# A change to a kernel

A Trainium2 kernel in raw Bass. Each change is traced through the code before it is run; then its result is given, and at the end why.

## The inputs

From the reference program:

~~~python
D_MODEL = 1024
BATCH = 1
SEQ = 512
DEPTH = 2
N_MIXERS = 4
EXPAND = 2
D_INNER = EXPAND * D_MODEL
EPS = 1e-6
SSD_HEAD_DIM = 64
SSD_HEADS = D_INNER // SSD_HEAD_DIM
SSD_GROUPS = 8
SSD_HPG = SSD_HEADS // SSD_GROUPS
SSD_STATE = 128
SSD_CONV = 5
SSD_CHUNK = 128
SSD_CONV_DIM = D_INNER + 2 * SSD_GROUPS * SSD_STATE
SSD_PROJ = D_INNER + SSD_CONV_DIM + 2 * SSD_HEADS
GLA_HEADS = 4
GLA_DK = D_MODEL // 2 // GLA_HEADS
GLA_DV = D_INNER // GLA_HEADS
GLA_RANK = 16
GLA_NORMALIZER = 16.0
GLA_CHUNK = 64
GLA_QK = GLA_HEADS * GLA_DK
GLA_PROJ = 2 * GLA_QK + 2 * D_INNER + 2 * GLA_RANK
HY_ORDER = 2
HY_SHORT = 3
HY_EMB = 33
HY_BANDS = (HY_EMB - 1) // 2
HY_FFN = 64
HY_INNER = 2
HY_FAST_PCT = 0.3
HY_SLOW_PCT = 1.5
HY_TARGET = 1e-2
HY_PROJ = (HY_ORDER + 2) * D_INNER
HY_FILT = 2 * HY_ORDER * D_INNER
ML_HEADS = 4
ML_DH = D_INNER // ML_HEADS
ML_DK = ML_DH // 2
ML_CONV = 5
ML_CHUNK = 64
ML_PROJ = 3 * D_INNER + 4 * ML_HEADS
DEPTH_2 = 1
CONV_CH = D_MODEL // 2
def setup_inputs(seed=0):
    out = dict(first_inputs(seed))
    for name, value in second_inputs(seed + 1).items():
        if name != "x":
            out[name + "_2"] = value
    return out
def setup_inputs(seed=0):
    import zlib
    import numpy as np
    out = dict(_drawn_inputs(seed))
    spreads = {}
    factors = {'ssd_d': 5.594,
     'ssd_gnorm': 3.005,
     'gla_norm': 3.199,
     'gla_b_gate': 8.0,
     'gla_onorm': 6.421,
     'norm_mix_g_2': 6.617,
     'conv_b_2': 4.364,
     'conv_ln_g_2': 7.59,
     'conv_ln_b_2': 8.0,
     'q_norm_g_2': 8.0,
     'kv_norm_g_2': 8.0,
     'norm_xattn_g_2': 8.0,
     'norm_mem_g_2': 8.0,
     'norm_mlp_g_2': 10.12,
     'final_norm_g_2': 7.969}
    for name, (base, spread) in spreads.items():
        noise = np.random.default_rng([zlib.crc32(name.encode()), seed]).standard_normal(out[name].shape)
        drawn = base * np.exp(spread * noise) if base else spread * noise
        out[name] = jnp.asarray(drawn.astype(out[name].dtype))
    for name, factor in factors.items():
        out[name] = (out[name] * factor).astype(out[name].dtype)
    return out
~~~

## The kernel

This version passes the check below. Parts that the changes do not touch are left out, as marked.

~~~python
from concourse import mybir
from contextlib import ExitStack
F32 = mybir.dt.float32
F32R = mybir.dt.float32r
I32 = mybir.dt.int32
ACT = mybir.ActivationFunctionType
ALU = mybir.AluOpType
AX = mybir.AxisListType
P = 128
T = 512
NT = T // P
D = 1024
KT = D // P
# ... lines 14 to 16 left out
SG = 8
SH = 32
HPG = SH // SG
HD = 64
GW = SI // SG
GH = 4
# ... lines 23 to 47 left out
def mm3(pe, out, lh, ll, rh, rl, first, last, skip=False):
# ... lines 49 to 55 left out
def add_units(c, views, tiles, m=P):
    first = len(c.units)
    for v in views:
# ... lines 59 to 62 left out
        c.tiles_before.append(c.tiles_before[-1] + tiles)
# ... lines 64 to 69 left out
    cut = [w[:, n % WS, 0:kt * cols].rearrange("p (k m) -> p k m", k=kt) for w in (c.w_hi, c.w_lo)]
# ... lines 71 to 96 left out
def free_value(c, t):
    return c.bank_free[t % SB], t // SB + 1
# ... lines 99 to 116 left out
def refine_rstd(dve, done, n, r, tmp, sums, width, eps=EPS):
    dve.tensor_scalar(tmp, sums, -0.5 / width, -0.5 * eps, ALU.mult, ALU.add).then_inc(done, 1)
# ... lines 119 to 123 left out
    dve.scalar_tensor_tensor(out=r, in0=tmp, scalar=1.5, in1=r, op0=ALU.add, op1=ALU.mult).then_inc(done, 1)
    dve.wait_ge(done, n + 4)
def square_tile(c, act, m, final, gain=None):
    n = c.squared
    c.squared += 1
    act.wait_ge(*final)
# ... lines 130 to 135 left out
def add_squares(c, pool, accs=None, tiles=KT):
    accs = accs or [c.sumsq]
    for m in range(tiles):
        for acc in accs:
# ... lines 140 to 144 left out
            else:
                pool.wait_ge(c.square_added, n)
                pool.tensor_tensor(acc[:, :], acc[:, :], c.sq[:, n % 2, :], ALU.add).then_inc(c.square_added, 1)
class NextNorm:
    def __init__(self, c, gain, sums=1):
# ... lines 150 to 152 left out
        self.ones = c.norms_summed
        self.squares = c.squares_ahead + KT * sums
# ... lines 155 to 159 left out
def scale_tile(c, act, nx, m, final):
    act.wait_ge(*final)
    act.activation(c.uh[:, m, :], c.h[:, m, :], ACT.Copy, scale=nx.gain(m)).then_inc(c.v_rounded, 1)
# ... lines 163 to 166 left out
def next_products(c, pe, nx):
    stream_products(c, pe, nx.n, lambda j: c.uh[:, j, :], lambda j: c.ul[:, j, :],
                    ready=lambda j: (c.v_rest, nx.v + j + 1))
    pe.wait_ge(c.square_added, nx.squares)
    pe.matmul(c.q[0][:, :], c.ones[:, :], c.sumsq[:, :], start=True, stop=True).then_inc(c.summed, 1)
    stream_products(c, pe, nx.n + 1, lambda j: c.uh[:, j, :], lambda j: c.ul[:, j, :])
def next_rough(c, act, nx):
    for n in (nx.n + 1, nx.n + 2):
        split_hi(c, act, n)
    act.wait_ge(c.summed, nx.ones + 1)
    act.activation(c.rstd, c.q[0][:, :], ACT.Ln, scale=1.0 / D, bias=c.eps[:, 0:1]).then_inc(c.rooted, 1)
    act.wait_ge(c.rooted, 2 * nx.ones + 1)
    act.activation(c.rstd, c.rstd, ACT.Exp, scale=-0.5).then_inc(c.rooted, 1)
    split_hi(c, act, nx.n + 3)
def next_fine(c, dve, nx):
    for n in (nx.n + 1, nx.n + 2):
        split_lo(c, dve, n)
    dve.wait_ge(c.rooted, 2 * nx.ones + 2)
# ... lines 185 to 188 left out
SSD_ROUNDS = SG + 2
SSD_AT = {(g, half): (g + 2, 4 + 3 * half) for g in range(SG) for half in range(2)}
SSD_AT[SG - 2, 1] = (SG + 1, 0)
SSD_OUT = {at: unit for unit, at in SSD_AT.items()}
def ssd_units(c, A):
    w_in, w_out = A["ssd_w_in"][0], A["ssd_w_out"][0]
    kview = lambda c0: w_in[:, c0:c0 + P].rearrange("(k p) m -> p k m", p=P)
    X0, B0, C0 = SI, 2 * SI, 2 * SI + SG * P
# ... lines 197 to 199 left out
    for i in range(NI):
        for k in range(NU):
# ... lines 202 to 205 left out
            elif k in (0, 1) and 0 < i <= SG:
                add_units(c, [kview((i - 1) * GW + k * P)], 1)
            elif k in (2, 3, 5, 6) and i < SG:
# ... lines 209 to 214 left out
def ssd_stage(nc, c, A, plan, gain):
# ... lines 216 to 221 left out
    nx = NextNorm(c, gain)
    with ExitStack() as ctx:
# ... lines 224 to 230 left out
        cum_rows = nc.dram_tensor("ssd_cum_rows", (NT, SG, 2, HPG, P), F32, kind="Internal").ap()
        cum_pairs = nc.dram_tensor("ssd_cum_pairs", (2, SG, 2, 2, T), F32, kind="Internal").ap()
# ... lines 233 to 236 left out
        with ExitStack() as pre:
            pb = lambda n, s, d=F32: pre.enter_context(nc.sbuf_tensor("dt_" + n, s, d))
# ... lines 239 to 241 left out
            squares = pb("squares", [P, D])
# ... lines 243 to 285 left out
            def _(pool):
                pool.memset(c.ones[:, :], 1.0).then_inc(s_zero, 1)
# ... lines 288 to 294 left out
                sel(out=c.ident_r[:, :], in_=c.ones[:, :], compare_op=ALU.is_equal, fill=0.0, base=0,
                    pattern=[[-1, P]], channel_multiplier=1).then_inc(s_const, 1)
                sel(out=c.ge[:, :], in_=c.ones[:, :], compare_op=ALU.is_ge, fill=0.0, base=0,
                    pattern=[[1, P]], channel_multiplier=-1).then_inc(s_const, 1)
                sel(out=c.le[:, :], in_=c.ones[:, :], compare_op=ALU.is_ge, fill=0.0, base=0,
# ... lines 300 to 348 left out
            def _(act):
                act.preload_act_table_set(LN_EXP)
                for t in range(NT):
# ... lines 352 to 354 left out
                    act.activation(squares[:, :], xrow[:, t, :], ACT.Square, accum_out=ssq[:, t:t + 1])\
# ... lines 356 to 376 left out
                act.wait_ge(*free_value(c, dt_tile))
# ... lines 378 to 387 left out
            def _(dve):
# ... lines 389 to 403 left out
                dve.tensor_scalar(s1[:, :], e[:, :], 2.0, None, ALU.add).then_inc(s_v, 1)
# ... lines 405 to 412 left out
                for j, d in enumerate((13, 11, 9, 7, 5, 3)):
                    dve.wait_ge(s_v, 5 + j)
                    dve.scalar_tensor_tensor(out=ser[:, :], in0=ser[:, :], scalar=1.0 / d, in1=s2[:, :],
                                             op0=ALU.add, op1=ALU.mult).then_inc(s_v, 1)
# ... lines 417 to 419 left out
                dve.scalar_tensor_tensor(out=ser[:, :], in0=ser[:, :], scalar=1.0, in1=s1[:, :],
                                         op0=ALU.add, op1=ALU.mult).then_inc(s_d1, 1)
                dve.tensor_scalar(raw[:, :], raw[:, :], 0.0, None, ALU.max).then_inc(s_d1, 1)
                dve.wait_ge(s_d1, 2)
                dve.scalar_tensor_tensor(out=dt[:, :], in0=ser[:, :], scalar=2.0, in1=raw[:, :],
                                         op0=ALU.mult, op1=ALU.add).then_inc(s_d1, 1)
# ... lines 426 to 430 left out
                dve.tensor_tensor_scan(cum[0:32, :], go[0:32, :], la[0:32, :], 0.0, ALU.mult, ALU.add)\
                   .then_inc(s_v, 1)
                dve.tensor_tensor_scan(cum[32:64, ::-1], go[32:64, ::-1], la[32:64, ::-1], 0.0, ALU.mult,
                                       ALU.add).then_inc(s_v, 1)
# ... lines 435 to 470 left out
        squares = mm[:, :, :, :].rearrange("p t h l -> p t (h l)")
        q = c.q
        (s_center, s_tap, s_silu, s_zsilu, s_tx, s_cb, s_xp, s_xw, s_cbm, s_cut,
         s_join, s_decay, s_t2, s_m, s_y, s_con, s_st, s_int, s_ee, s_asm, s_sq, s_nrm,
# ... lines 475 to 480 left out
        G = range(SG)
# ... lines 482 to 485 left out
        for g in range(1, SG):
# ... lines 487 to 490 left out
        def conv_tile(g, j):
            return (2 * g, 2 * g + 1, 2 * SG + g, 3 * SG + g)[j]
# ... lines 493 to 509 left out
        def _(sp):
# ... lines 511 to 528 left out
            for j in range(RING, NT * SG):
                i, k = (j - RING) // NT + 1, (j - RING) % NT + 3
                after.setdefault(unit_from(i, k) + 4, []).append(j)
            for g in range(1, SG):
# ... lines 533 to 544 left out
                    sp.wait_ge(s_cw, 16 * 12)
                    load_steps(n - first - 5)
                if n == first + 9:
                    load_exponents(0)
                for j in after.get(n, ()):
                    if j > 0:
                        load_steps(j)
                    else:
                        load_exponents(-j)
            c.load_gate_weights(sp)
            load_unit(c, sp, end + 3)
        @part.gpsimd
        def _(pool):
            pool.wait_ge(s_go, 3)
            pool.wait_ge(s_ut, KT)
            def complete(g, p):
                base = 6 * g + 3 * p
                for d, a in ((0, slice(P, T)), (1, slice(0, T - P))):
                    pool.wait_ge(s_asm, base + 2 + d)
                    if d:
                        pool.wait_ge(s_fin, base + 1)
                    pool.tensor_tensor(y[:, p, a], y[:, p, a], parts[:, d * (T - P):(d + 1) * (T - P)],
                                       ALU.add).then_inc(s_fin, 1)
                pool.wait_ge(s_fin, base + 2)
                pool.wait_ge(s_zsilu, g + 1)
                pool.tensor_tensor(y[:, p, :], y[:, p, :], zs[:, g % 2, p, :], ALU.mult).then_inc(s_fin, 1)
            def join_steps(i, k):
                for pg, t in JOIN.get((i, k), ()):
                    pool.wait_ge(s_cut, 4 * pg + t + 1)
                    flat_steps = [steps[:, (4 * pg + t) % RING, d, :, :].rearrange("p h l -> p (h l)") for d in range(2)]
                    pool.tensor_tensor(flat_steps[0], flat_steps[0], flat_steps[1], ALU.add).then_inc(s_join, 1)
            for i, k in slots:
# ... lines 577 to 582 stand in the diff
                if k == 7:
                    join_steps(i, k)
                    complete(g, 0)
                if 2 <= k <= 5:
                    t = k - 2
                    pool.wait_ge(s_cbm, 2 * g + 2)
                    n = 4 * g + t
                    ways = [work[:, j, :] for j in (n % 2, 2)]
                    if n >= 2:
                        pool.wait_ge(s_m, n - 1)
                    for d in range(2):
                        if d and n:
                            pool.wait_ge(s_t2, 3 * n)
                        pool.tensor_tensor(ways[d].rearrange("p (h l) -> p h l", h=HPG),
                                           again(cbm[:, d, t * P:(t + 1) * P], HPG),
                                           spread(head(dtc, d, t, g), P), ALU.mult).then_inc(s_t2, 1)
                    pool.wait_ge(s_t2, 3 * n + 2)
                    pool.tensor_tensor(ways[0], ways[0], ways[1], ALU.add).then_inc(s_t2, 1)
                if k < 7:
                    join_steps(i, k)
            c.second_mixer_set_up(pool, [(s_nrm, SG), (s_y, 4 * SG), (s_st, 7 * SG), (s_m, 4 * SG)])
            add_squares(c, pool)
        @part.tensor
        def _(pe):
            def y_intra(g, t):
                pe.wait_ge(s_m, 4 * g + t + 1)
                if t == 0:
                    pe.wait_ge(s_xp, 3 * g + 3)
                    pe.wait_ge(s_xw, 4 * g + 4)
                for p in range(2):
                    for h in range(2):
# ... lines 614 to 631 left out
            def y_inter(g, p, d):
                dst = q[(2, 3, 4, 2)[2 * p + d]]
                if (p, d) == (0, 0):
                    pe.wait_ge(s_st, 7 * g + 7)
                if (p, d) == (1, 0) and g:
                    pe.wait_ge(s_rs, 2 * g - 1)
                if (p, d) == (1, 1):
                    pe.wait_ge(s_asm, 6 * g + 2)
                for t in (range(1, NT) if d == 0 else range(NT - 1)):
                    j = t - 1 if d == 0 else 2 - t
                    a = slice(d * GW + p * P, d * GW + (p + 1) * P)
                    b = slice(t * P, (t + 1) * P)
                    last = pe.matmul(dst[:, b], st[:, j, a], cmat(g)[:, b], start=True, stop=True)
                last.then_inc(s_int, 1)
            for i, k in slots:
                g, f = i - 1, i - 2
                n = unit_in(i, k)
                if n is not None:
                    if (i, k) in SSD_OUT:
                        pe.wait_ge(s_yl, SSD_OUT[i, k][0] + 1)
                        stream_products(c, pe, n, lambda j: yh[:, j, :], lambda j: yl[:, j, :])
                    else:
                        stream_products(c, pe, n, lambda j: c.uh[:, j, :], lambda j: c.ul[:, j, :])
                if (i, k) == (0, 4):
                    pe.wait_ge(s_v, 13)
                    pe.wait_ge(s_h, KT)
                    for j, src in enumerate((dt, la, cum)):
                        for t in range(NT):
                            last = pe.transpose(q[1 + j][:, t * 64:(t + 1) * 64], src[:, t * P:(t + 1) * P],
                                                c.ident[0:64, 0:64])
                    last.then_inc(s_t, 1)
                if (i, k) == (0, 5):
# ... lines 664 to 672 stand in the diff
                if k == 0:
                    pe.wait_ge(s_silu, g + 1)
                    if g == 0:
                        pe.wait_ge(s_v, 17)
                        pe.wait_ge(s_a, 5)
                    if g:
                        pe.wait_ge(s_asm, 6 * g)
                    for t in range(NT):
                        for j in range(2):
                            a = (t % 2) * GW + j * P
                            pe.transpose(q[t // 2][:, a:a + P], xt[:, g % 2, j, t * P:(t + 1) * P],
                                         c.ident[:, :])
                    for t in range(NT):
                        last = pe.transpose(q[2][:, t * P:(t + 1) * P], bct[:, 0, t * P:(t + 1) * P],
                                            c.ident[:, :])
                    last.then_inc(s_tx, 1)
                    for t in range(NT):
                        b = slice(t * P, (t + 1) * P)
                        last = pe.matmul(q[3][:, b], bct[:, 0, b], cmat(g)[:, b], start=True, stop=True)
                    last.then_inc(s_cb, 1)
                if 2 <= k <= 4:
                    contributions(g, k - 2)
                if 3 <= k <= 6:
                    y_intra(g, k - 3)
                if k == 6:
                    for d in range(2):
                        y_inter(g, 0, d)
                    y_inter(g, 1, 0)
                if k == 7:
                    y_inter(g, 1, 1)
            next_products(c, pe, nx)
        @part.scalar
        def _(act):
            act.wait_ge(s_par, 2)
            for i, k in slots:
# ... lines 708 to 735 left out
                if pi == NI - 1 and pk in (4, 7):
                    for j in range(4):
                        final = free_value(c, tile_of(pi, pk) + j)
                        scale_tile(c, act, nx, (pk - 4) // 3 * 4 + j, final)
                        square_tile(c, act, (pk - 4) // 3 * 4 + j, final)
# ... lines 741 to 754 left out
                if k == 1 and f in G:
                    act.wait_ge(s_fin, 6 * f + 6)
                    act.wait_ge(s_y, 4 * f + 4)
                    for p in range(2):
                        act.activation(squares[:, p, :], y[:, p, :], ACT.Square).then_inc(s_sq, 1)
# ... lines 760 to 784 left out
                if k == 7:
                    if i in G:
                        for j in CONV:
                            act.wait_ge(*free_value(c, tile_of(i, j)))
# ... lines 789 to 791 left out
                    if g in G:
                        act.wait_ge(*free_value(c, tile_of(i, 1)))
# ... lines 794 to 798 left out
        def _(dve):
# ... lines 800 to 802 left out
            def close(i, k, j):
# ... lines 804 to 806 left out
                if f:
                    dve.wait_ge(*free_value(c, tile_of(*SSD_AT[f - 1, half]) + j))
                dve.tensor_tensor(c.h[:, m, :], c.h[:, m, :], bank(c, t)[:, :], ALU.add)\
                   .then_inc(c.bank_free[t % SB], 1)
            def assemble(g, p):
# ... lines 812 to 820 left out
                dve.scalar_tensor_tensor(out=y[:, p, :], in0=xt[:, g % 2, p, :], scalar=par[:, col:col + 1],
                                         in1=q[p][:, :], op0=ALU.mult, op1=ALU.add).then_inc(s_asm, 1)
# ... lines 823 to 826 left out
            for i, k in slots:
                g, f = i - 1, i - 2
                pi, pk = before(i, k)
                if (pi, pk) in plan and pk in CONV:
# ... lines 831 to 834 left out
                    for tp, last in ((0, 0), (1, 0), (3, 0), (4, 1)):
                        o = tp - 2
                        a, b = max(0, -o), T - max(0, o)
                        ins = dve.scalar_tensor_tensor(out=dst[:, a:b], in0=src[:, a + o:b + o],
                                                       scalar=tap(tp, ct), in1=dst[:, a:b], op0=ALU.mult,
                                                       op1=ALU.add)
# ... lines 841 to 858 left out
                if (pi, pk) in SSD_OUT:
                    of, half = SSD_OUT[pi, pk]
                    for j in range(1, 4):
                        close(pi, pk, j)
                        if of == SG - 1:
                            scale_rest(c, dve, nx, half * 4 + j - 1)
                    if of == SG - 1:
# ... lines 866 to 917 left out
                if 3 <= k <= 5 and g in G:
# ... lines 919 to 924 left out
                    else:
# ... lines 926 to 931 left out
                        dve.tensor_tensor(st[:, j, :], st[:, j, :], q[2 + j % 2][:, :], ALU.add)\
# ... lines 933 to 938 left out
GLA_OUT = {(f + 1, 10 + j): (f, 2 * j, 2) for f in (0, 1, 3) for j in range(4)}
GLA_OUT.update({(3, 10 + j): (2, j, 1) for j in range(4)})
GLA_OUT.update({(4, 0): (2, 4, 2), (4, 1): (2, 6, 1), (4, 2): (2, 7, 1)})
GLA_Z = {(i, k): j for i in range(GH) for j, k in enumerate((6, 7, 9, 11) if i == 0 else (6, 7, 8, 9))}
def gla_units(c, A):
    w_in, w_out = A["gla_w_in"][0], A["gla_w_out"][0]
    QK = GH * P
# ... lines 946 to 948 left out
    for i in range(GH + 1):
        for k in range(NU):
            if (i, k) in GLA_OUT:
                f, m, tiles = GLA_OUT[i, k]
                a = m * P
                add_units(c, [w_out[f * GV:(f + 1) * GV, a:a + tiles * P].rearrange("(k p) m -> p k m", p=P)], tiles)
            elif i < GH and (k < 6 or (i, k) in GLA_Z):
# ... lines 956 to 963 left out
def gla_stage(nc, c, A, plan, gain, gains):
    par, at = c.par, c.at
    w_in = A["gla_w_in"][0]
    QK = GH * P
    NU = GLA_SLOTS
    slots = [(i, k) for i in range(GH + 1) for k in range(NU)] + [(GH + 1, 0)]
    first = c.next_unit
    c.next_unit = end = first + 1 + len(plan)
    nx = NextNorm(c, gains, sums=2)
    STEPS = [(0, 0), (1, NT - 1), (0, 1), (1, NT - 2), (0, 2), (1, NT - 3)]
    with ExitStack() as ctx:
# ... lines 975 to 977 left out
        wg = sb("w_gates", [32, 2, GH * P])
# ... lines 979 to 999 left out
        (s_zero, s_gate, s_act, s_lg, s_cen, s_small, s_e, s_kc, s_qc, s_g, s_hi, s_lo, s_att, s_kt, s_kth, s_ktl,
         s_am, s_ath, s_atl, s_vt, s_vth, s_vtl, s_con, s_cs, s_st, s_sth, s_stl, s_in, s_sq, s_rs, s_on,
# ... lines 1002 to 1008 left out
        G = range(GH)
# ... lines 1010 to 1015 left out
        def out_tile(f, m):
            at_ = next(at for at, (e, m0, n) in GLA_OUT.items() if e == f and m0 <= m < m0 + n)
            return tile_of(*at_) + m - GLA_OUT[at_][1]
        def y_cut(f, half):
            if f == GH - 1:
# ... lines 1021 to 1048 left out
        def _(pe):
# ... lines 1050 to 1068 left out
            for i, k in slots:
# ... lines 1070 to 1090 left out
                if k == 0:
                    if g:
                        pe.wait_ge(s_on, 4 * g)
                    else:
                        pe.wait_ge(*free_value(c, c.tiles_before[first]))
# ... lines 1096 to 1100 left out
                if 3 <= k <= 6:
                    j = k - 3
                    pe.wait_ge(*free_value(c, tile_of(g, 2 + j)))
# ... lines 1104 to 1132 left out
                        mm3(pe, q[t][:, :], ath[:, b], atl[:, b], vh[:, t, :], vl[:, t, :], True, False,
                            skip=True)
                if 8 <= k <= 13:
                    if k < 13:
                        contribution(g, k - 7)
                    inter(g, k - 8)
            stream_products(c, pe, nx.n, lambda j: c.uh[:, j, :], lambda j: c.ul[:, j, :],
                            ready=lambda j: (c.v_rest, nx.v + j + 1))
            pe.wait_ge(s_both, 1)
            pe.matmul(q[0][:, :], c.ones[:, :], c.sumsq[:, :], start=True, stop=True)
            pe.matmul(q[1][:, :], c.ones[:, :], ks[:, :], start=True, stop=True).then_inc(c.summed, 1)
            stream_products(c, pe, nx.n + 1, lambda j: c.uh[:, j, :], lambda j: c.ul[:, j, :])
        @part.scalar
        def _(act):
            def silu(g):
                for j in range(4):
                    act.wait_ge(*free_value(c, tile_of(g, z_slot(g, j))))
                act.activation(zs[:, :, :], zs[:, :, :], ACT.Silu).then_inc(s_z, 1)
                act.preload_act_table_set(LN_EXP)
            def round_y(f, half):
                a = slice(2 * half, 2 * half + 2)
                act.wait_ge(s_y, 4 * f + 2 * half + 2)
                if 0 < f < GH - 1 and not half:
                    act.wait_ge(c.tile_done, c.tiles_before[plan[f, 13] + 1])
                act.activation(y_cut(f, half)[0][:, :, :], zs[:, a, :], ACT.Copy).then_inc(s_yh, 1)
            for n in range(first, first + 2):
                split_hi(c, act, n)
            for i, k in slots:
                g, f = i, i - 1
                pi, pk = before(i, k)
                if unit_in(i, k) is not None:
                    split_hi(c, act, unit_in(i, k) + 2)
# ... lines 1165 to 1172 stand in the diff
                    act.wait_ge(s_in, 6 * f + 6)
                    for t in range(NT):
                        if f or t:
                            act.wait_ge(s_sq, 4 * f + t)
                        act.activation(con[:, :], q[t][:, :], ACT.Square, accum_out=ssq[:, t:t + 1])\
                           .then_inc(s_sq, 1)
                    act.wait_ge(s_sq, 4 * f + 4)
                    act.activation(rstd[:, :], ssq[:, :], ACT.Ln, scale=1.0 / GV, bias=c.eps[:, 0:1])\
                       .then_inc(s_rs, 1)
                    act.wait_ge(s_rs, 2 * f + 1)
                    act.activation(rstd[:, :], rstd[:, :], ACT.Exp, scale=-0.5).then_inc(s_rs, 1)
                    if f == 0:
                        silu(f)
                if k == 1 and g in G:
                    act.wait_ge(s_gate, g + 1)
                    if g:
                        act.wait_ge(s_kt, g)
                    for d in range(2):
                        b = par[:, at["gla_b_gate"] + 4 * d + g:at["gla_b_gate"] + 4 * d + g + 1]
                        act.activation(em[:, d, :], q[d][:, :], ACT.Abs, bias=b).then_inc(s_act, 1)
                        act.wait_ge(s_act, 6 * g + 3 * d + 1)
                        act.activation(em[:, d, :], em[:, d, :], ACT.Exp, scale=-1.0).then_inc(s_act, 1)
                        act.wait_ge(s_act, 6 * g + 3 * d + 2)
                        act.activation(em[:, d, :], em[:, d, :], ACT.Ln, bias=1.0).then_inc(s_act, 1)
                if k == 2 and g in G:
                    act.wait_ge(s_cen, 5 * g + 5)
                    act.activation(ep[:, :, :], lg[:, :, :], ACT.Exp, scale=1.0 / 16).then_inc(s_e, 1)
                    act.activation(em[:, :, :], lg[:, :, :], ACT.Exp, scale=-1.0 / 16).then_inc(s_e, 1)
                    for b in (mid, tot, dif):
                        act.activation(b[:, :, :], b[:, :, :], ACT.Exp, scale=1.0 / 16).then_inc(s_e, 1)
                    act.wait_ge(s_g, 4 * g + 4)
                    if g:
# ... lines 1205 to 1207 left out
                if i == GH and k in (1, 2):
# ... lines 1209 to 1222 left out
                if k in (5, 6) and f in G and i < GH:
# ... lines 1224 to 1238 left out
                if k == (10 if g == GH - 1 else 11) and 0 < g < GH:
# ... lines 1240 to 1242 left out
            act.wait_ge(c.summed, nx.ones + 1)
# ... lines 1244 to 1246 left out
            act.wait_ge(c.rooted, 2 * nx.ones + 1)
# ... lines 1248 to 1252 left out
        def _(dve):
# ... lines 1254 to 1265 left out
            for i, k in slots:
# ... lines 1267 to 1291 left out
                if (pi, pk) in GLA_OUT:
                    e, m0, tiles = GLA_OUT[pi, pk]
                    for m in range(m0, m0 + tiles):
                        t = out_tile(e, m)
                        dve.wait_ge(c.tile_done, t + 1)
                        if e:
                            dve.wait_ge(*free_value(c, out_tile(e - 1, m)))
                        dve.tensor_tensor(c.h[:, m, :], c.h[:, m, :], bank(c, t)[:, :], ALU.add)\
                           .then_inc(c.bank_free[t % SB], 1)
                        if e == GH - 1 and m > m0:
                            scale_rest(c, dve, nx, m - 1)
                    if e == GH - 1:
# ... lines 1304 to 1321 left out
                if k == 1 and g in G:
# ... lines 1323 to 1326 left out
                    for d in range(2):
                        b = par[:, at["gla_b_gate"] + 4 * d + g:at["gla_b_gate"] + 4 * d + g + 1]
                        dve.wait_ge(s_act, 6 * g + 3 * d + 3)
                        dve.tensor_scalar(lg[:, d, :], q[d][:, :], b, 0.0, ALU.add, ALU.min).then_inc(s_lg, 1)
# ... lines 1331 to 1334 left out
                        dve.tensor_tensor_scan(v(lg[:, d, :]), v(go[:, d, :]), v(lg[:, d, :]), 0.0, ALU.mult,
                                               ALU.add).then_inc(s_lg, 1)
# ... lines 1337 to 1353 left out
                if k == 2 and g in G:
                    dve.wait_ge(s_e, 5 * g + 5)
                    dve.wait_ge(*free_value(c, tile_of(g, 0)))
                    dve.wait_ge(*free_value(c, tile_of(g, 1)))
# ... lines 1358 to 1367 left out
                if i == GH and k in (1, 2):
# ... lines 1369 to 1375 left out
                if k == 5 and g in G:
# ... lines 1377 to 1388 left out
                    if f in G:
                        dve.wait_ge(s_sq, 4 * f + 4)
                    dve.tensor_tensor(con[:, :], att[:, 0, :], att[:, 1, :], ALU.add).then_inc(s_am, 1)
# ... lines 1392 to 1394 left out
                if k in (5, 6) and f in G and i < GH:
                    rest_y(f, k - 5)
                if 8 <= k <= 13 and g in G:
# ... lines 1398 to 1403 left out
                    else:
                        dve.scalar_tensor_tensor(out=st[:, d, :], in0=st[:, d, :], scalar=tot[:, d, t:t + 1],
                                                 in1=con[:, :], op0=ALU.mult, op1=ALU.add).then_inc(s_st, 1)
# ... lines 1407 to 1412 left out
            dve.wait_ge(c.square_added, nx.squares)
            dve.scalar_tensor_tensor(out=ks[:, :], in0=c.sumsq[:, :], scalar=EPS, in1=qs[:, :], op0=ALU.mult,
                                     op1=ALU.add).then_inc(s_both, 1)
            for n in (nx.n + 1, nx.n + 2):
                split_lo(c, dve, n)
            dve.wait_ge(c.rooted, 2 * nx.ones + 2)
# ... lines 1419 to 1474 left out
def mix_project_stage(nc, c, A, cqh, cql, ckh, ckl, tbl, ks, z):
    par, at, q = c.par, c.at, c.q
    fine = c.refinements
    with ExitStack() as pre:
        pb = lambda n, s, d=F32: pre.enter_context(nc.sbuf_tensor("mixp_" + n, s, d))
        sem = stage_semaphores(nc, "mixp_")
        lat = pb("latent", [P, 5, T])
        sq = pb("squares", [P, 5, T])
# ... lines 1483 to 1496 left out
        (s_p, s_sq, s_sum, s_rs, s_ln, s_lh, s_ll, s_tb, s_j, s_kh, s_kl, s_ta, s_jn) = (sem(n) for n in (
# ... lines 1498 to 1503 left out
        def _(sp):
            sp.wait_ge(c.tile_done, c.tiles_before[n0 - 3])
            sp.dma_start(posi[:, :], A["positions_2"][0:1, :].broadcast_to([P, T])).then_inc(s_p, 16)
            sp.dma_start(cst[:, :], A["rope_rows"]).then_inc(s_p, 16)
            for n in range(n0, n0 + N + 2):
                load_unit(c, sp, n)
        @part.gpsimd
        def _(pool):
            pool.memset(z[:, :, 0:PAD], 0.0).then_inc(s_jn, 1)
            pool.memset(join[:, :], 0.0).then_inc(s_jn, 1)
            for e, k0 in enumerate((64, 96)):
                pool.wait_ge(s_jn, 2 + e)
                pool.affine_select(out=join[:, :].rearrange("k (a b) -> k a b", a=4),
                                   in_=join[:, :].rearrange("k (a b) -> k a b", a=4),
                                   compare_op=ALU.not_equal, fill=1.0, base=-k0,
                                   pattern=[[0, 4], [-1, 32]], channel_multiplier=1).then_inc(s_jn, 1)
            pool.wait_ge(c.refined, fine)
            for m in range(KT):
                pool.tensor_tensor(c.h[:, m, :], c.h[:, m, :], c.sumsq[:, :], ALU.mult).then_inc(s_first, 1)
            for e in range(CT):
                pool.wait_ge(s_sig, e + 1)
                pool.tensor_tensor(z[:, e, PAD:], lin[:, e % 2, :], sig[:, e % 2, :], ALU.mult).then_inc(s_z, 1)
        @part.tensor
        def _(pe):
            for k in range(N + 1):
                if k < N:
                    stream_products(c, pe, n0 + k, lambda j: c.uh[:, j, :], lambda j: c.ul[:, j, :])
                if k in (4, 6):
                    e = (k - 4) // 2
                    pe.wait_ge(s_sq, (3, 5)[e])
                    for j in (range(3), range(3, 5))[e]:
# ... lines 1535 to 1541 stand in the diff
        @part.scalar
        def _(act):
            for n in range(n0, n0 + 2):
                split_hi(c, act, n)
            for k in range(N + 1):
                t = tile(k - 1) if k else None
                if 1 <= k <= 5:
                    act.wait_ge(*free_value(c, t))
                    act.activation(sq[:, k - 1, :], lat[:, k - 1, :], ACT.Square).then_inc(s_sq, 1)
                if k < N:
                    split_hi(c, act, n0 + k + 2)
                if k in (5, 7):
                    e = (k - 5) // 2
                    act.wait_ge(s_sum, e + 1)
                    act.activation(rs[:, e, :], q[e][:, :], ACT.Ln, scale=1.0 / (QL, KL)[e],
                                   bias=c.eps[:, 0:1]).then_inc(s_rs, 1)
                    act.wait_ge(s_rs, 2 * e + 1)
                    act.activation(rs[:, e, :], rs[:, e, :], ACT.Exp, scale=-0.5).then_inc(s_rs, 1)
                    act.wait_ge(s_ln, (3, 5)[e])
                    if e == 0:
                        act.activation(cqh[:, :, :], lat[:, 0:3, :], ACT.Copy).then_inc(s_lh, 1)
                    else:
                        act.activation(ckh[:, :, :], lat[:, 3:5, :], ACT.Copy).then_inc(s_lh, 1)
                if k == 5:
                    act.wait_ge(s_tb, 11)
# ... lines 1567 to 1573 stand in the diff
                    e = (k - 8) // 2
                    act.wait_ge(*free_value(c, t))
                    act.activation(sig[:, e % 2, :], sig[:, e % 2, :], ACT.Sigmoid).then_inc(s_sig, 1)
        @part.vector
        def _(dve):
            for n in range(n0, n0 + 2):
                split_lo(c, dve, n)
            TWO_PI = (6.28125, 0.0019350051879882812, 3.0199159819567e-07)
            for k in range(N + 1):
                t = tile(k - 1) if k else None
                if 1 <= k <= 5:
                    dve.wait_ge(c.tile_done, t + 1)
                    dve.tensor_tensor(lat[:, k - 1, :], bank(c, t)[:, :], c.rstd, ALU.mult)\
                       .then_inc(c.bank_free[t % SB], 1)
                if k < N:
                    split_lo(c, dve, n0 + k + 2)
                if k == 1:
                    dve.wait_ge(s_p, 32)
                    dve.tensor_copy(ang[:, :], posi[:, :]).then_inc(s_tb, 1)
                    dve.wait_ge(s_tb, 1)
                    dve.tensor_scalar(ang[:, :], ang[:, :], cst[:, 0:1], None, ALU.mult).then_inc(s_tb, 1)
                    dve.wait_ge(s_tb, 2)
                    dve.tensor_scalar(trn[:, :], ang[:, :], 1.0 / 6.283185307179586, 12582912.0, ALU.mult,
                                      ALU.add).then_inc(s_tb, 1)
                if k == 2:
                    dve.wait_ge(s_tb, 3)
                    dve.tensor_scalar(trn[:, :], trn[:, :], -12582912.0, None, ALU.add).then_inc(s_tb, 1)
                    for j, part in enumerate(TWO_PI):
                        dve.wait_ge(s_tb, 4 + j)
                        dve.scalar_tensor_tensor(out=ang[:, :], in0=trn[:, :], scalar=-part, in1=ang[:, :],
                                                 op0=ALU.mult, op1=ALU.add).then_inc(s_tb, 1)
                if k == 3:
                    dve.wait_ge(s_tb, 7)
                    dve.tensor_scalar(ang[:, :], ang[:, :], cst[:, 1:2], None, ALU.add).then_inc(s_tb, 1)
                    dve.wait_ge(s_tb, 8)
                    dve.tensor_scalar(trn[:, :], ang[:, :], 3.14159265, -6.283185307179586, ALU.is_gt,
                                      ALU.mult).then_inc(s_tb, 1)
                    dve.wait_ge(s_tb, 9)
                    dve.tensor_tensor(ang[:, :], ang[:, :], trn[:, :], ALU.add).then_inc(s_tb, 1)
                    dve.wait_ge(s_tb, 10)
                    dve.tensor_scalar(ang[:, :], ang[:, :], 3.1415925, -3.1415925, ALU.min, ALU.max)\
                       .then_inc(s_tb, 1)
                if k in (5, 7):
                    e = (k - 5) // 2
                    dve.wait_ge(s_rs, 2 * e + 2)
                    refine_rstd(dve, s_fine, 4 * e, rs[:, e, :], trn[:, :], q[e][:, :], (QL, KL)[e])
                    for j in (range(3), range(3, 5))[e]:
                        g = at["q_norm_g_2"] + j if e == 0 else at["kv_norm_g_2"] + j - 3
                        dve.scalar_tensor_tensor(out=lat[:, j, :], in0=lat[:, j, :], scalar=par[:, g:g + 1],
                                                 in1=rs[:, e, :], op0=ALU.mult, op1=ALU.mult)\
                           .then_inc(s_ln, 1)
                    dve.wait_ge(s_lh, e + 1)
                    lo, hi, src = ((cql, cqh, lat[:, 0:3, :]), (ckl, ckh, lat[:, 3:5, :]))[e]
                    dve.tensor_tensor(lo[:, :, :], src, hi[:, :, :].bitcast(F32), ALU.subtract)\
                       .then_inc(s_ll, 1)
                if k == 6:
                    dve.wait_ge(s_ta, 1)
                    dve.tensor_scalar(tbl[:, :], tbl[:, :], cst[:, 2:3], None, ALU.mult).then_inc(s_tb, 1)
                    dve.wait_ge(s_tb, 12)
                    dve.wait_ge(c.tile_done, t + 1)
                    dve.tensor_tensor(krt[:, :], bank(c, t)[:, :], tbl[:, :], ALU.mult)\
                       .then_inc(c.bank_free[t % SB], 1)
                    dve.wait_ge(*free_value(c, t))
# ... lines 1637 to 1643 stand in the diff
                    e = (k - 7) // 2
                    dve.wait_ge(c.tile_done, t + 1)
                    if e >= 2:
                        dve.wait_ge(s_z, e - 1)
                    dst = lin if k % 2 else sig
                    dve.tensor_tensor(dst[:, e % 2, :], bank(c, t)[:, :], c.rstd, ALU.mult)\
                       .then_inc(c.bank_free[t % SB], 1)
                if 9 <= k:
                    for n in (2 * k - 18, 2 * k - 17):
                        w, b = at["conv_w_2"] + CT * n, at["conv_b_2"]
                        if n == 0:
                            dve.wait_ge(s_jn, 1)
                            dve.wait_ge(s_z, 1)
                            dve.tensor_scalar(q[4][:, :], z[:, 0, 0:T], par[:, w:w + 1], par[:, b:b + 1],
                                              ALU.mult, ALU.add).then_inc(s_tap, 1)
                        else:
                            dve.wait_ge(s_tap, n)
                            dve.scalar_tensor_tensor(out=q[4][:, :], in0=z[:, 0, n:n + T],
                                                     scalar=par[:, w:w + 1], in1=q[4][:, :], op0=ALU.mult,
                                                     op1=ALU.add).then_inc(s_tap, 1)
    return part
def mix_attention_stage(nc, c, A, cqh, cql, ckh, ckl, tbl, ks, z, gates, acc):
    par, at, q = c.par, c.at, c.q
    LAST = CT - 1
    taps = [(m, k) for m in range(LAST) for k in range(CW)][12:]
    with ExitStack() as ctx:
        sb = lambda n, s, d=F32: ctx.enter_context(nc.sbuf_tensor("att_" + n, s, d))
        sem = stage_semaphores(nc, "att_")
        prod = sb("tap_products", [P, 2, T])
        v = sb("v", [P, NT, MH * QN])
        second = sb("queries", [P, T])
# ... lines 1675 to 1700 left out
        def _(pool):
# ... lines 1702 to 1705 left out
            for e in range(1, CW):
# ... lines 1707 to 1709 left out
                pool.tensor_tensor(acc[:, LAST, :], acc[:, LAST, :], prod[:, e % 2, :], ALU.add)\
                    .then_inc(s_add, 1)
        @part.tensor
        def _(pe):
# ... lines 1714 to 1726 left out
            def scores(h):
                pe.wait_ge(*free_value(c, tile(query(h))))
                pe.wait_ge(*free_value(c, tile(key(h))))
# ... lines 1730 to 1749 left out
            def outputs(h):
                pe.wait_ge(s_pt, 3 * h + 3)
                if h == 0:
                    for t in range(tile(values(0)), tile(values(0)) + 4):
                        pe.wait_ge(*free_value(c, t))
# ... lines 1755 to 1787 left out
        def _(act):
# ... lines 1789 to 1814 left out
            def sigmoids(pairs):
                for p in pairs:
                    act.wait_ge(*free_value(c, tile(gate(2 * p))))
                    act.wait_ge(*free_value(c, tile(gate(2 * p + 1))))
# ... lines 1819 to 1861 left out
        def _(dve):
            done = [0]
            def conv(n):
                for m, k in taps[done[0]:done[0] + n]:
# ... lines 1866 to 1873 left out
                    if k == 0:
                        dve.wait_ge(c.conv_gated, m + 1)
                        dve.tensor_scalar(dst, src, par[:, w:w + 1], par[:, b:b + 1], ALU.mult, ALU.add)\
                           .then_inc(s_tap, 1)
                    else:
                        dve.scalar_tensor_tensor(out=dst, in0=src, scalar=par[:, w:w + 1], in1=q[4][:, :],
                                                 op0=ALU.mult, op1=ALU.add).then_inc(s_tap, 1)
# ... lines 1881 to 1943 left out
def merge_stage(nc, c, A, gates, acc, memh, meml, first_gain, gain):
    par, at, q = c.par, c.at, c.q
    with ExitStack() as ctx:
# ... lines 1947 to 1952 left out
        s_mean, s_cen, s_sq, s_var, s_rs, s_fine, s_n, s_si, s_chi, s_clo, s_hi, s_lo, s_add = (sem(n) for n in (
# ... lines 1954 to 1965 left out
        nx = NextNorm(c, gain)
# ... lines 1967 to 1976 left out
        def _(pe):
# ... lines 1978 to 1980 left out
            for m in range(CT):
                last = pe.matmul(q[0][:, :], c.ones[:, :], acc[:, m, :], start=m == 0, stop=m == CT - 1)
            last.then_inc(s_mean, 1)
            for k in range(N):
# ... lines 1985 to 1993 left out
                if k == 0:
                    for m in range(CT):
                        pe.wait_ge(s_sq, m + 1)
                        last = pe.matmul(q[1][:, :], c.ones[:, :], sq[:, m, :], start=m == 0, stop=m == CT - 1)
# ... lines 1998 to 2009 left out
        def _(act):
# ... lines 2011 to 2013 left out
            for k in range(N + 1):
                if k < N:
                    split_hi(c, act, n0 + k + 2)
                if k == 0:
                    for m in range(CT):
                        act.wait_ge(s_cen, m + 1)
                        act.activation(sq[:, m, :], acc[:, m, :], ACT.Square).then_inc(s_sq, 1)
# ... lines 2021 to 2055 left out
                if k > 8:
                    scale_tile(c, act, nx, k - 9, free_value(c, tile(k - 1)))
                    square_tile(c, act, k - 9, free_value(c, tile(k - 1)))
# ... lines 2059 to 2064 left out
        def _(pool):
            for m in range(KT):
                pool.wait_ge(*free_value(c, tile(m // 2) + m % 2))
                pool.wait_ge(*free_value(c, tile(4 + m // 2) + m % 2))
                pool.tensor_tensor(gates[:, m, :], gates[:, m, :], gates[:, KT + m, :], ALU.add)\
# ... lines 2070 to 2072 left out
        def _(dve):
            for n in range(n0, n0 + 2):
                split_lo(c, dve, n)
            for k in range(N + 1):
                if k < N:
                    split_lo(c, dve, n0 + k + 2)
                if k == 0:
                    dve.wait_ge(s_mean, 1)
                    for m in range(CT):
                        dve.scalar_tensor_tensor(out=acc[:, m, :], in0=q[0][:, :], scalar=-1.0 / CC,
                                                 in1=acc[:, m, :], op0=ALU.mult, op1=ALU.add)\
# ... lines 2084 to 2093 left out
                if k == 1:
                    dve.wait_ge(s_rs, 2)
                    dve.wait_ge(s_sq, CT)
# ... lines 2097 to 2125 left out
                if k > 8:
                    t, m = tile(k - 1), k - 9
                    dve.wait_ge(c.tile_done, t + 1)
                    dve.scalar_tensor_tensor(out=c.h[:, m, :], in0=c.h[:, m, :], scalar=first_gain(m),
                                             in1=bank(c, t)[:, :], op0=ALU.mult, op1=ALU.add)\
# ... lines 2131 to 2155 left out
def cross_stage(nc, c, A, memh, meml, gain):
# ... lines 2157 to 2159 left out
    with ExitStack() as ctx:
# ... lines 2161 to 2175 left out
        nx = NextNorm(c, gain)
# ... lines 2177 to 2186 left out
        def _(pe):
# ... lines 2188 to 2192 left out
            def scores(h):
                pe.wait_ge(*free_value(c, tile(query[h])))
                pe.wait_ge(*free_value(c, tile(key[h])))
# ... lines 2196 to 2210 left out
            def turn_v(h):
                pe.wait_ge(*free_value(c, tile(value[h])))
# ... lines 2213 to 2278 left out
        def _(act):
# ... lines 2280 to 2338 left out
            for k in range(1, 5):
                split_hi(c, act, out + k + 2)
                for m in (2 * k - 2, 2 * k - 1):
                    scale_tile(c, act, nx, m, free_value(c, tile(out) + m))
                    square_tile(c, act, m, free_value(c, tile(out) + m))
            next_rough(c, act, nx)
        @part.vector
        def _(dve):
# ... lines 2347 to 2415 left out
            for k in range(1, 5):
                split_lo(c, dve, out + k + 2)
                for j in range(2):
# ... lines 2419 to 2421 left out
                    dve.tensor_tensor(c.h[:, m, :], c.h[:, m, :], bank(c, t)[:, :], ALU.add)\
# ... lines 2423 to 2428 left out
def mlp_stage(nc, c, A, out, gain):
# ... lines 2430 to 2433 left out
    with ExitStack() as ctx:
# ... lines 2435 to 2439 left out
        s_sq, s_hi, s_lo = sem("squares"), sem("rounded"), sem("rest")
# ... lines 2441 to 2448 left out
        squares = c.squares_ahead + KT - 1
# ... lines 2450 to 2461 left out
        def _(pe):
# ... lines 2463 to 2470 left out
            def token_sums(src, first):
                for t in range(NT):
                    last = pe.matmul(c.q[4][:, t:t + 1], src[:, t * P:(t + 1) * P], c.ones[:, 0:1],
# ... lines 2474 to 2486 left out
            pe.wait_ge(c.square_added, squares)
            token_sums(c.sumsq, True)
            pe.wait_ge(c.square_ready, squares + 1)
            token_sums(c.sq[:, squares % 2, :], False).then_inc(s_tok, 1)
            to_rows(KT - 1)
        @part.scalar
        def _(act):
            for n in range(n0, n0 + 2):
                split_hi(c, act, n)
            for k in range(N + 1):
                if k < N:
                    split_hi(c, act, n0 + k + 2)
                if k and (k - 1) // KT % 2 == 0:
# ... lines 2500 to 2502 left out
                    act.wait_ge(*free_value(c, t))
                    if e >= 2:
                        act.wait_ge(s_lo, e - 1)
                    act.activation(sq[:, m % 2, :], r_[:, m % 2, :], ACT.Square).then_inc(s_sq, 1)
                    act.wait_ge(s_sq, e + 1)
# ... lines 2508 to 2510 left out
                if k > LAST:
                    square_tile(c, act, k - 1 - LAST, free_value(c, tile(k - 1)))
# ... lines 2513 to 2526 left out
        def _(pool):
            add_squares(c, pool, tiles=KT - 1)
        @part.vector
        def _(dve):
            for n in range(n0, n0 + 2):
                split_lo(c, dve, n)
            for k in range(N + 1):
                if k and (k - 1) // KT % 2 == 0:
# ... lines 2535 to 2538 left out
                    if e >= 2:
                        dve.wait_ge(s_sq, e - 1)
# ... lines 2541 to 2547 left out
                elif k:
# ... lines 2549 to 2552 left out
                    if k > 2 * KT:
                        dve.wait_ge(*free_value(c, tile(k - 1 - 2 * KT)))
                    dve.tensor_tensor(c.h[:, m, :], c.h[:, m, :], bank(c, t)[:, :], ALU.add)\
                       .then_inc(c.bank_free[t % SB], 1)
                    if k > LAST:
                        dve.wait_ge(*free_value(c, t))
# ... lines 2559 to 2568 left out
def build(nc, A, out):
# ... lines 2570 to 2572 left out
    with ExitStack() as ctx:
        sb = lambda n, s, d=F32: ctx.enter_context(nc.sbuf_tensor(n, s, d))
        sem = lambda n: ctx.enter_context(nc.semaphore(n))
# ... lines 2576 to 2590 left out
        c.ones, c.ident = sb("ones", [P, P]), sb("ident", [P, P])
# ... lines 2592 to 2742 left out
~~~

## The check

Each version is built for the chip and then run in the instruction-level simulator with its race detector on. The run must end, and the outputs must be finite and agree with the reference within bounds. A version can fail by a data race, a semaphore race, a deadlock, NaN or inf, wrong values, a read of memory that it has not written, or a refusal by the build. The simulator fills memory that was never written with NaN and refuses most reads of bytes that still belong to an earlier tile. The race detector takes semaphore waits and drains, with what follows from them, as order. Queue order serves between TensorE's matmuls and transposes, except in the row-tile case below; on another engine it does not order a compute instruction's write after an earlier compute instruction's read, whatever the distance. It also counts as data races, when nothing orders them, two engines on one PSUM bank and 32-partition quadrant, reads included; two matmuls from different row tiles of one tiling mode into one bank and quadrant; and two Pool instructions in which different Q7 cores both read or both write the same 16 partitions, the cores being counted from each operand's start partition. A wait on an engine's compute instruction covers its earlier compute instructions. Most reads of SBUF or PSUM bytes last written under another tensor's name are refused, padding included.

## Change 1, to the kernel above

~~~diff
--- before.py
+++ after.py
@@ -577,6 +577,10 @@
                 g = i - 1
                 if k == 0 and i - 2 in G:
                     complete(i - 2, 1)
+                if k == 1 and 0 <= i - 2 < SG - 1:
+                    pool.wait_ge(s_sq, 3 * (i - 2) + 2)
+                    pool.tensor_tensor(squares[:, 0, :], squares[:, 0, :], squares[:, 1, :], ALU.add)\
+                        .then_inc(s_sq, 1)
                 if g not in G:
                     join_steps(i, k)
                     continue
@@ -664,9 +668,10 @@
                     pe.wait_ge(s_v, 15)
                     pe.matmul(q[0][:, 0:NT * 64], c.ones[:, :], flat(lac), start=True, stop=True).then_inc(s_t, 1)
                 if k == 1 and f in G:
-                    pe.wait_ge(s_sq, 2 * f + 2)
-                    for p in range(2):
-                        last = pe.matmul(q[4][:, :], c.ones[:, :], squares[:, p, :], start=p == 0, stop=p == 1)
+                    tiles = 1 if f < SG - 1 else 2
+                    pe.wait_ge(s_sq, 3 * f + (3 if tiles == 1 else 2))
+                    for p in range(tiles):
+                        last = pe.matmul(q[4][:, :], c.ones[:, :], squares[:, p, :], start=p == 0, stop=p == tiles - 1)
                     last.then_inc(s_nrm, 1)
                 if g not in G:
                     continue
@@ -1165,8 +1170,9 @@
                 if GLA_OUT.get((pi, pk), (0,))[0] == GH - 1:
                     _, m0, tiles = GLA_OUT[pi, pk]
                     for m in range(m0, m0 + tiles):
+                        scale_tile(c, act, nx, m, free_value(c, out_tile(GH - 1, m)))
+                    for m in range(m0, m0 + tiles):
                         final = free_value(c, out_tile(GH - 1, m))
-                        scale_tile(c, act, nx, m, final)
                         square_tile(c, act, m, final)
                         square_tile(c, act, m, final, gain)
                 if k == 0 and f in G:
@@ -1535,7 +1541,7 @@
                         last = pe.matmul(q[e][:, :], c.ones[:, :], sq[:, j, :], start=j in (0, 3),
                                          stop=j in (2, 4))
                     last.then_inc(s_sum, 1)
-                if k == 7:
+                if k == 8:
                     pe.wait_ge(s_tb, 13)
                     pe.wait_ge(s_jn, 4)
                     pe.matmul(q[2][:, :], join[:, :], krt[:, :], start=True, stop=True).then_inc(s_j, 1)
@@ -1567,7 +1573,7 @@
                     act.wait_ge(s_first, KT)
                     act.activation(tbl[:, :], ang[:, :], ACT.Sin).then_inc(s_ta, 1)
                     act.preload_act_table_set(LN_EXP)
-                if k == 8:
+                if k == 9:
                     act.wait_ge(s_j, 1)
                     act.activation(ks[64:P, 0, :], q[2][64:P, :], ACT.Copy).then_inc(s_kh, 1)
                 if k >= 8 and k % 2 == 0:
@@ -1637,7 +1643,7 @@
                     dve.tensor_tensor(krt[:, :], krt[:, :], c.rstd, ALU.mult).then_inc(s_tb, 1)
                     dve.tensor_scalar(tbl[:, :], tbl[:, :], float(QN + QR) ** -0.5, None, ALU.mult)\
                        .then_inc(s_tb, 1)
-                if k == 8:
+                if k == 9:
                     dve.wait_ge(s_kh, 1)
                     dve.tensor_copy(ks[64:P, 1, :], q[2][64:P, :]).then_inc(s_kl, 1)
                 if k >= 7:
~~~

### Trace

1. The hunks in order.
 - Pool, SSD: at k == 1 with 0 <= i-2 < 7 it adds `squares[:, 1, :]` into `squares[:, 0, :]`, waiting on and incrementing `s_sq`.
 - PE, SSD: one matmul into q[4] for f < 7, two for f = 7; new `s_sq` thresholds.
 - Act, GLA: both `scale_tile` calls of a unit now precede its `square_tile` calls.
 - PE, mixp: the join matmul into q[2] moves from k 7 to 8.
 - Act, mixp: the copy of q[2] into `ks[64:P, 0]` moves from k 8 to 9.
 - DVE, mixp: the copy of q[2] into `ks[64:P, 1]` moves from k 8 to 9.

2. Counts of `s_sq` in SSD. Act increments twice per f (`for p in range(2)`) and Pool once for f = 0..6. f = 0: Act gives 1 and 2, Pool waits for 3*0+2 = 2 and gives 3, PE waits for 3. f = 3: Act gives 10 and 11, Pool waits for 11 and gives 12, PE waits for 12. f = 7: the base is 21, Act gives 22 and 23, and PE waits for 3*7+2 = 23. The guard `0 <= i - 2 < SG - 1` covers i = 2..8, and `tiles = 1 if f < SG - 1` covers the same f, so both sides agree.

3. Two engines now increment `s_sq`. Can Act's increment for f+1 arrive before Pool's for f, so that PE reads an unfinished sum? Act for f+1 first executes `act.wait_ge(s_fin, 6 * f + 6)` with its own f, which is 6(f+1)+6. That last increment comes from `complete(f+1, 1)`, issued by Pool at (f+3, 0), after the new add at (f+2, 1). A wait on an engine's compute instruction covers its earlier compute instructions, so Pool's increment is ordered ahead. In the other direction Pool waits for both of Act's increments. With f = 7, `s_fin` >= 48 likewise covers Pool's value 21. Each wait has one set of increments that can meet it.

4. Memory of the new add. `squares` is a view of `mm`, whose halves 0 and 1 Act has just written under that name; Act had waited for `s_y` 4f+4, so PE's reads of `mm` for round f are over. Pool reads both halves only after `s_sq` 3f+2. The operands are SBUF, [128, 512] each, with the output equal to in0 on the same partitions, legal here for GpSimd, which the Trainium skill's GPSIMD page bars from PSUM. PE reads half 0 after Pool's completion increment.

 The next writer of `mm` is in left-out lines. If it is ordered behind `s_nrm`, that increment follows the PE matmul, which follows Pool's add, so Pool's read of half 1 is covered as well. Any other waiter on `s_sq` in this stage would be in left-out lines too; none is printed.

5. Sum on PE: with tiles = 1, p = 0 has start = True and stop = True, and ones.T @ (s0 + s1) equals the former two-matmul group up to rounding. With tiles = 2, start is at p = 0 and stop at p = 1. `last` is set in either case and `s_nrm` rises once per f. The set-up's wait `(s_nrm, SG)` still reaches 8.

6. Can the new Pool wait close a cycle? Pool at (i, 1) needs Act's squares for f. Those need `s_fin` 6f+6, which Pool gave at (i, 0) in `complete(i-2, 1)`, and `s_y` 4f+4, from y_intra of round f at (i-1, 6). Behind the wait stands `join_steps(i, 1)`. Act would have to need that join before its k == 1 squares for a cycle to form; the JOIN table and Act's lines 741 to 754 are left out. PE at (i, 1) newly depends, through Pool's order, on any join that `join_steps(i, 0)` issues, whose `s_cut` producer is also unseen. The printed lines show no cycle: Pool's other k == 1 work is only that join, and its products start at k == 2.

7. GLA hunk. The units with e = 3 are (4, 10..13), with m0 = 0, 2, 4, 6 and two tiles each. For m0 = 0 Act now does scale 0, scale 1, square 0 twice, square 1 twice. Does scale 1 wait on something DVE does only later? DVE adds tile 0, adds tile 1 (incrementing `bank_free`), and only then runs `scale_rest(m - 1)`. So scale 1's `free_value` is met without DVE needing Act's scale 1. For m0 = 6 the order is the same.
 `v_rounded` still rises in m order, and the sequence of `square_tile` calls, hence n = c.squared, is unchanged, so Pool's two-accumulator order matches. The earlier write of `uh[:, 1]` still follows tile 1's completion, by which time the PE products reading `uh` for the projections, ending at (3, 9), are complete: matmuls complete in program order per the Trainium skill's TensorE page. `final` is recomputed in the second loop before its use.

8. mixp loop size: five latent units, one rope unit, and eight lin/sig units (CT = 512/128 = 4) give N = 14 and k = 0..14. So k = 8 and 9 both occur, and k = 8 is below N for PE.

9. PE's waits at k = 8. `s_tb` values: 1 to 3 at k = 1, 4 to 7 at k = 2, 8 to 11 at k = 3, then at k = 6 12, 13 (krt) and 14. `s_tb` >= 13 covers krt. `s_jn`: two memsets and two selects make 4. Does anything overwrite krt or join between 7 and 8? DVE at k = 7 writes `trn`, `rs`, `lat`, `lo` and `lin`; at k = 8 it writes `sig`; at both, `split_lo` also writes `w_lo`. None is krt by name; the declarations are left out, and nothing printed gives an alias.

10. The removed wait at DVE k = 8 (`s_kh`, standing for `s_j`). What did it also order? The `sig[:, 0]` write at k = 8 has no earlier lin/sig user. DVE's reuse of q[0], q[1] for the refinement has its own `s_rs`. At k = 9 the wait is back, ahead of the q[4] taps. Bank q[2] has PE's write, Act's read behind `s_j`, and DVE's read behind `s_kh`, so no pair of engines is loose on the bank.

11. Deadlock in mixp: PE's join follows the products of unit n0+8, whose splits Act and DVE issue at k = 6 and whose tile needs earlier evacuations. Act at k = 9 waits for it, DVE at k = 9 for Act. Act at k = 8 waits for `free_value` of the tile DVE evacuates at k = 8, which no longer sits behind `s_kh`. Act at k = 9 has `split_hi(n0 + 11)` in front, dependent only on loads and PE's earlier units. The chain runs forward.

12. Later readers: `ks` is read in the attention stage by scores, after `free_value` on query and key tiles evacuated after k = 14; if DVE does those evacuations, they cover its k = 9 copy, and through `s_kh` Act's. The copy needs no new table. Any attention write of q[2] waits likewise only if its left-out lines sit behind those evacuations.

13. Weighing: nothing printed fails. The riskiest access is Pool's in-place add on `squares` with its shared semaphore, closed by `act.wait_ge(s_fin, 6 * f + 6)` and by PE's wait for 3f+3. What remains is unseen: the next writer of `mm`, `s_sq` waiters, JOIN slots, aliases of krt, and the attention stage's writes of q[2]. The forecast is a pass.

Verdict before the run: it passes the check (chance of passing: 84 in 100).

### Result

The version passed the check. It also gave the right result on a Trainium2 chip.

## Why change 1 passed

A near version deadlocked:

~~~text
DeadlockException: Deadlock detected!
simulate(): machine quiescent with 52 timeline(s) still parked — deadlock:
  core 0 I-11894: parked on SemWait { wait: SyncWait { sync_type: semaphore, id: 114, ant_name: Some("bank_free1"), wait_mode: sem_ge_imm, wait_value: Some(65), wait_reg: None }, receive_overhead_ns: 8 }
  core 0 I-1311: parked on SemWait { wait: SyncWait { sync_type: semaphore, id: 223, ant_name: Some("mixp_sigmoids"), wait_mode: sem_ge_imm, wait_value: Some(1), wait_reg: None }, receive_overhead_ns: 35 }
[cut]
~~~

From that version to this one:

~~~diff
--- before.py
+++ after.py
@@ -1644,5 +1644,5 @@
                     dve.tensor_scalar(tbl[:, :], tbl[:, :], float(QN + QR) ** -0.5, None, ALU.mult)\
                        .then_inc(s_tb, 1)
-                if k == 8:
+                if k == 9:
                     dve.wait_ge(s_kh, 1)
                     dve.tensor_copy(ks[64:P, 1, :], q[2][64:P, :]).then_inc(s_kl, 1)
~~~

The join copy could most easily have broken on DVE. Within one trip its `ks[64:P, 1, :]` block stands before the block that evacuates the tile. At k = 8 that evacuation writes `sig` and increments `c.bank_free[t % SB]`, and Act's k = 8 sigmoid waits on it through `act.wait_ge(*free_value(c, t))`. Act issues the `ks[64:P, 0, :]` copy, which increments `s_kh`, only at k = 9.

The line that keeps it right is the DVE guard `if k == 9:`. By then DVE has passed its k = 8 evacuation, so Act can finish the sigmoid, reach k = 9 and increment `s_kh`.

The near version kept `if k == 8:` on DVE. DVE waited for `s_kh` before evacuating, while Act waited for that evacuation before reaching the copy. The message fits: one instruction is parked on `bank_free1` at 65, likely Act's sigmoid wait, and another on `mixp_sigmoids` at 1, likely Pool's `pool.wait_ge(s_sig, e + 1)` with e = 0. DVE's own wait is not in the shown part.

The rule comes from the code: engines run their queues in order, so a wait must not stand ahead of work that its producer needs.

The trace in hindsight. The forecast was right. Step 11 decided it: Act at k = 8 waits for the tile DVE evacuates at k = 8, "which no longer sits behind `s_kh`". That is the very cycle of the near version. The recount agrees: N = 14, `s_tb` 13 for `krt`, `s_jn` 4, `s_sq` 3f + 3 for f below 7 and 23 at f = 7.

Steps 4, 6, 9 and 12 rested partly on left-out lines: the next writer of `mm`, the `JOIN` slots, a possible alias of `krt`, and the attention stage's use of q[2]. The pass settles these for the simulator's program. The chip run gave the right result, but by itself does not prove every order.

To carry over. When a producer's instruction moves to a later loop trip, move the consumer's wait as well, or check that nothing queued behind that wait on the consumer's engine is needed by the producer's engine before it reaches the moved instruction.
